# A change to a kernel

A Trainium2 kernel in raw Bass. Each change is traced through the code before it is run; then its result is given, and at the end why.

## The inputs

From the reference program:

~~~python
D_MODEL = 1024
BATCH = 1
SEQ = 1024
DEPTH = 1
DEC_BATCH = 8
DEC_SEQ = 8
PAST_LEN = 4096
PAGE_SIZE = 128
N_HEADS = 8
HEAD_DIM = 64
N_KV_HEADS = 2
GROUP = N_HEADS // N_KV_HEADS
ATTN_DIM = N_HEADS * HEAD_DIM
KV_DIM = N_KV_HEADS * HEAD_DIM
N_IDX_HEADS = 4
IDX_DIM = 64
TOPK_MAX = 256
CONV_DIM = D_MODEL - ATTN_DIM
CONV_WIDTH = 3
MIX_DIM = ATTN_DIM + CONV_DIM
D_FF = 2816
PLE_DIM = 256
ROPE_THETA = 10000.0
RMS_EPS = 1e-6
Q_BLOCK = 128
_SPLITS = (ATTN_DIM, KV_DIM, KV_DIM, N_IDX_HEADS * IDX_DIM, IDX_DIM, N_IDX_HEADS, CONV_DIM, CONV_DIM, CONV_DIM)
PROJ_DIM = ATTN_DIM + 2 * KV_DIM + N_IDX_HEADS * IDX_DIM + IDX_DIM + N_IDX_HEADS + 3 * CONV_DIM
kernel_name = 'hybrid_dsa_shortconv_macaron_step'
_drawn_inputs = setup_inputs
def setup_inputs(seed: int = 0) -> dict:
    key = jax.random.key(seed)
    ks = jax.random.split(key, 32)
    f32 = jnp.float32
    n_pages = PAST_LEN // PAGE_SIZE
    n_pool = (DEC_BATCH * n_pages * 5) // 4
    def nrm(k, shape, scale):
        return jax.random.normal(k, shape, f32) * scale
    def gain(k, shape):
        return 1.0 + 0.05 * jax.random.normal(k, shape, f32)
    page_table = jax.random.permutation(ks[0], n_pool)[:DEC_BATCH * n_pages].reshape(DEC_BATCH, n_pages).astype(jnp.int32)
    return {
        'x_prompt': nrm(ks[1], (BATCH, SEQ, D_MODEL), 1.0),
        'x_sample': nrm(ks[2], (DEC_BATCH, DEC_SEQ, D_MODEL), 1.0),
        'cache_k': nrm(ks[3], (DEPTH, n_pool, PAGE_SIZE, N_KV_HEADS, HEAD_DIM), 1.0),
        'cache_v': nrm(ks[4], (DEPTH, n_pool, PAGE_SIZE, N_KV_HEADS, HEAD_DIM), 1.0),
        'cache_idx_k': nrm(ks[5], (DEPTH, n_pool, PAGE_SIZE, IDX_DIM), 1.0),
        'state_conv': nrm(ks[6], (DEPTH, DEC_BATCH, CONV_WIDTH - 1, CONV_DIM), 1.0),
        'page_table': page_table,
        'p_prompt': nrm(ks[7], (DEPTH, BATCH, SEQ, PLE_DIM), 1.0),
        'p_sample': nrm(ks[8], (DEPTH, DEC_BATCH, DEC_SEQ, PLE_DIM), 1.0),
        'g_ffn1': gain(ks[9], (DEPTH, D_MODEL)),
        'w1_gate': nrm(ks[10], (DEPTH, D_MODEL, D_FF), D_MODEL ** -0.5),
        'w1_up': nrm(ks[11], (DEPTH, D_MODEL, D_FF), D_MODEL ** -0.5),
        'w1_down': nrm(ks[12], (DEPTH, D_FF, D_MODEL), D_FF ** -0.5),
        'g_mix': gain(ks[13], (DEPTH, D_MODEL)),
        'w_in': nrm(ks[14], (DEPTH, D_MODEL, PROJ_DIM), D_MODEL ** -0.5),
        'conv_w': nrm(ks[15], (DEPTH, CONV_WIDTH, CONV_DIM), CONV_WIDTH ** -0.5),
        'w_out': nrm(ks[16], (DEPTH, MIX_DIM, D_MODEL), MIX_DIM ** -0.5),
        'g_ffn2': gain(ks[17], (DEPTH, D_MODEL)),
        'w2_gate': nrm(ks[18], (DEPTH, D_MODEL, D_FF), D_MODEL ** -0.5),
        'w2_up': nrm(ks[19], (DEPTH, D_MODEL, D_FF), D_MODEL ** -0.5),
        'w2_down': nrm(ks[20], (DEPTH, D_FF, D_MODEL), D_FF ** -0.5),
        'g_ple': gain(ks[21], (DEPTH, D_MODEL)),
        'w_ple_gate': nrm(ks[22], (DEPTH, D_MODEL, D_MODEL), D_MODEL ** -0.5),
        'w_ple_proj': nrm(ks[23], (DEPTH, PLE_DIM, D_MODEL), PLE_DIM ** -0.5),
        'g_final': gain(ks[24], (D_MODEL,)),
    }
def setup_inputs(seed=0):
    import zlib
    import numpy as np
    out = dict(_drawn_inputs(seed))
    spreads = {}
    factors = {'g_ffn2': 3.735, 'g_ple': 7.362}
    for name, (base, spread) in spreads.items():
        noise = np.random.default_rng([zlib.crc32(name.encode()), seed]).standard_normal(out[name].shape)
        drawn = base * np.exp(spread * noise) if base else spread * noise
        out[name] = __import__('jax').numpy.asarray(drawn.astype(out[name].dtype))
    for name, factor in factors.items():
        out[name] = (out[name] * factor).astype(out[name].dtype)
    return out
~~~

## The kernel

This version passes the check below. Parts that the changes do not touch are left out, as marked.

~~~python
import numpy as np
import concourse.bass as bass
from concourse import mybir
from contextlib import ExitStack
f32, f32r, bf16, i32 = mybir.dt.float32, mybir.dt.float32r, mybir.dt.bfloat16, mybir.dt.int32
fp16 = mybir.dt.float16
ALU, ACT, AX = mybir.AluOpType, mybir.ActivationFunctionType, mybir.AxisListType
D, FF = 1024, 2816
SEQ, NB, DT = 1024, 8, 8
NS = NB * DT
T = SEQ + NS
KT, FT = D // 128, FF // 128
# ... lines 13 to 16 left out
TOPK = 256
HALF = PAST // 2
HW = HALF + DT
NEG = -3.0e38
OFF = -float(2 ** 100)
WIDTH = (576, 512)
BASE = (0, 576)
CHUNKS = ((0, 1), (2,))
CH = ((0, 288), (288, 288), (0, 512))
GROUP = (0, 0, 1)
BLOCKS = ((0, 1, 2, 3), (4, 5, 6, 7))
# ... lines 28 to 31 left out
T_IK, T_K, T_Q, T_V, T_CONV = 2, 3, 4, 8, 9
RING, PROD = 4, 3
K_RING, V_RING = 4, 8
DVE_LO = {4: 1, 7: 4}
POOL_LO = [kt for kt in range(KT) if kt not in DVE_LO.values()]
SEARCH = {"A": (2, 3), "B1": (4, 5), "B2": (6, 7)}
EARLY = 20
# ... lines 39 to 55 left out
def weave(main, groups, first=0, last=None):
# ... lines 57 to 66 left out
class Plan:
# ... lines 68 to 116 left out
    def out_proj(self, g):
        out = []
        for m in range(N_OUT):
            w = self.weight("ring", N_IN + m)
            for c in CHUNKS[g]:
                out += self.product("out", w, c, m) + [("sq", 2, c, m)]
        return out
    def embeds(self, g, rows):
        out = []
        for m in rows:
            w = self.weight("ring", N_IN + N_OUT + m)
            for c in CHUNKS[g]:
# ... lines 129 to 135 stand in the diff
        groups = []
        for s in range(len(units) + 2):
            now, one, two = [units[i] if 0 <= i < len(units) else None for i in (s, s - 1, s - 2)]
# ... lines 139 to 146 stand in the diff
    def samples(self):
        logits, slot, at = [], {}, {}
        for ch in range(16):
            for i in range(5 if ch % 4 == 3 else 4):
                slot["kq", ch, i] = len(logits)
                logits.append((ch, i))
        piece = lambda k: ("kq", *divmod(k, 4))
        put = lambda s, e: at.setdefault(s, []).append(e)
        for ch in range(16):
            n = 5 if ch % 4 == 3 else 4
            end = slot["kq", ch, n - 1]
            for i in range(n):
# ... lines 159 to 171 stand in the diff
            if k >= V_RING:
                s = max(s, slot[("vp", *divmod(k - V_RING, 4))])
            put(s, (5, ("kl", k)))
        groups = [[("kl", k)] for k in range(K_RING)] + [[("ks", 0, 0)]]
        for s in range(max(at) + 1):
            groups.append([e for rank, e in sorted(at.get(s, []), key=lambda a: a[0])])
        return groups
    def order(self):
        squares = lambda k, c: [[("sq", k, c, m)] for m in range(KT)]
        flat = lambda groups: [e for g in groups for e in g]
        ev = [("begin",)] + flat(squares(0, 0)) + [("weights",)] + self.norm(0, 0) + flat(squares(0, 1)) + self.norm(0, 1)
        first = self.two_chunks(0, range(FT))
        first = weave(first, [[("ga", i)] for i in range(NB * PAGES // 2)], 1, 140)
        ev += weave(first, squares(0, 2) + [[("sums", 0, 2)]], 20, 120)
        ev += self.down(0, PAIRS - 1, 0, 1)
        last = self.down(0, PAIRS - 1, 1, 1)
# ... lines 188 to 195 stand in the diff
        side += [[("bt", "A", j)] for j in range(27, 32)]
        side += [[("spread", 0, 2)] + [("scale", 0, 2, m) for m in range(4)], [("room", "A"), ("bties", 2)],
                 [("scale", 0, 2, m) for m in range(4, KT)], [("bties", 3)], [("vtr", 0)]]
        side += [[("st", j)] for j in range(8)]
        ev += weave(first, side, 13, None)
# ... lines 201 to 212 left out
        side = [[("iw", 1)]] + [[("isc", b, h, i) for i in range(len(idx_pieces(b)))] for b in BLOCKS[1] for h in range(4)]
# ... lines 214 to 217 left out
        side = [[("bt", "B1", j)] for j in range(EARLY, 32)] + [[("room", "B1")]] + [[("bties", b)] for b in SEARCH["B1"]]
# ... lines 219 to 226 left out
        side = squares(3, 0) + self.norm(3, 0, True) + squares(3, 1) + self.norm(3, 1, True) + [[("pe", 0)], [("pe", 1)]]
# ... lines 228 to 233 left out
        end = len(first) - 4
# ... lines 235 to 266 left out
    def n(self, kind, *key):
        return self.count[kind][key]
    def total(self, kind):
        return len(self.count.get(kind, ()))
    def number(self):
        self.ordered = {}
        def add(kind, *key):
            table = self.count.setdefault(kind, {})
            assert key not in table, (kind, key)
            table[key] = len(table) + 1
        for e in self.events:
            kind = e[0]
            if self.ends(e):
                name, w, c, key = self.products[e[1]]
                if name == "gate":
                    add("unit", *key, c)
                elif name == "in":
                    t, = key
                    if t < T_V:
                        add("in_act", e[1])
                        add("rope", t, c)
                        if t != T_IK:
                            add("in_dve", e[1])
                    elif t == T_V:
                        add("in_act", e[1])
                    else:
                        add(("in_act", "in_dve", "in_dve")[conv_part(t)[1]], e[1])
                        if conv_part(t)[1] == 2:
                            add("conv", conv_part(t)[0], c)
                elif name in ("out", "pg", "pj"):
                    add(name, *key, c)
            elif kind == "d":
# ... lines 299 to 318 left out
def program(nc, t_in, t_out, x_spill, idx_flat):
# ... lines 320 to 324 left out
    with ctx:
# ... lines 326 to 329 left out
        XA, XNA, XB, XNB, H, P, FREE = 63488, 81920, 118784, 135168, 167936, 180736, 197120
        ones = at("ones", [128, 128], f32, 0)
        ident = at("ident", [128, 2, 128], f32, 512)
# ... lines 333 to 338 left out
        iw = at("iw", [128, 9, 4], f32, 4416)
        bits = at("bits", [128, 32], i32, 4576)
        wgt = at("wgt", [128, 2, 128], f32, 4704)
        dg = at("dg", [128, 2, 128], f32, 4704)
        rstd = at("rstd", [128, 3, 2, 4], f32, 5728)
        small, small_i = at("small", [128, 64], f32, 5824), at("small_i", [128, 9], i32, 6080)
        carry = small[:, 0:8].rearrange("p (a b) -> p a b", b=2)
        mxr, nb, rs, ri = [small[:, 8 + 2 * j:10 + 2 * j] for j in range(4)]
        mx2, cnt, reached, room = small[:, 24:28].rearrange("p (a b) -> p a b", b=2), small[:, 28:36], small[:, 36:38], small[:, 38:40]
        s_reached, s_other, eps = small[:, 40:41], small[:, 41:42], small[:, 42:43]
        smx = small[:, 43:53].rearrange("p (a b) -> p a b", b=5)
# ... lines 350 to 356 stand in the diff
        lo = {("w", s): at(f"w_lo{s}", [128, KT, 128], f32r, 22528 + 4096 * s) for s in range(RING)}
        hi.update({("d", s): at(f"d_hi{s}", [128, KT, 128], f32r, 47104 + 4096 * s) for s in range(2)})
        lo.update({("d", s): at(f"d_lo{s}", [128, KT, 128], f32r, 55296 + 4096 * s) for s in range(2)})
        tb = [at(f"tb{i}", [128, WIDTH[0]], f32, 47104 + 2304 * i) for i in range(4)]
        rope = [at(f"rope{g}", [128, 2, WIDTH[g]], f32, 56320) for g in range(2)]
        x = [at("xa", [128, KT, WIDTH[0]], f32, XA), at("xb", [128, KT, WIDTH[1]], f32, XB)]
# ... lines 363 to 370 left out
        sq = [at(f"sq{s}", [128, 512], f32, FREE + 2048 * s) for s in range(3)]
        ssq = [at("ssq_a", [128, WIDTH[0]], f32, FREE + 6144), at("ssq_b", [128, WIDTH[1]], f32, FREE + 8448)]
# ... lines 373 to 432 left out
        ps = ctx.enter_context(nc.psum_tensor("ps", [128, 8, 512], f32))
# ... lines 434 to 437 left out
        own = lambda c: slice(CH[c][0], CH[c][0] + CH[c][1])
# ... lines 439 to 446 left out
        sq_done, ssq_done, sums_done, rms_done, recip_done = sem("sq_done"), sem("ssq_done"), sem("sums_done"), sem("rms_done"), sem("recip_done")
# ... lines 448 to 451 left out
        in_act, in_dve, rope_mul, rope_done = sem("in_act"), sem("in_dve"), sem("rope_mul"), sem("rope_done")
# ... lines 453 to 460 left out
        qk_done, smax_done, max_step, nb_done, exp_done, ri_done, dg_done = sem("qk_done"), sem("smax_done"), sem("max_step"), sem("nb_done"), sem("exp_done"), sem("ri_done"), sem("dg_done")
        tr_done, pt_done, pv_done, inv_done, o_done = sem("tr_done"), sem("pt_done"), sem("pv_done"), sem("inv_done"), sem("o_done")
# ... lines 463 to 470 left out
        def wait(eng, s, v):
            if v > 0:
                eng.wait_ge(s, v)
        def x_final(eng, k, c, m):
            if k == 0:
                eng.wait_ge(x_loaded[c][m // 4], 16)
            elif k in (1, 3):
                eng.wait_ge(acc_done, n("down", k // 2, PAIRS - 1, c, m))
            elif k == 2:
# ... lines 480 to 485 stand in the diff
            return slice(64 * (u % 2), 64 * (u % 2) + 64), u // 2
        unit_no = lambda b, r: 8 * b + r
        block = ctx.enter_context(nc.Block())
        @block.sync
        def _(sp):
# ... lines 491 to 504 left out
            def begin():
                dma(x[0][:, 0:4, own(0)], t_in["x_in"][:, 0:4, 0:CH[0][1]]).then_inc(x_loaded[0][0], 16)
                dma(consts[:, :], t_in["consts"]).then_inc(consts_loaded, 16)
                dma(ident[:, :, :], t_in["ident_tri"]).then_inc(consts_loaded, 16)
                load(0)
                load(1)
                dma(x[0][:, 0:4, own(1)], t_in["x_in"][:, 0:4, CH[1][0]:WIDTH[0]]).then_inc(x_loaded[1][0], 16)
# ... lines 512 to 560 left out
            def kv_load(k):
# ... lines 562 to 570 left out
                for b in range(2):
                    for r in range(2):
                        kt, vt, page = k_tile(k) + 2 * b + r, v_tile(k) + 2 * b + r, numbers[4 * (k % 4) + 2 * b + r]
# ... lines 574 to 580 left out
            def embed(g):
# ... lines 582 to 599 left out
        def _(pool):
# ... lines 601 to 609 left out
            def scale(k, c, m):
# ... lines 611 to 648 left out
            def keys(ch, i):
# ... lines 650 to 653 left out
            def mix(g):
                pool.wait_ge(mix_hi, 2 * g + 1)
                g_.tensor_tensor(xn_lo[g][:, 4:8, :], convf[g][:, :, :], xn_hi[g][:, 4:8, :].bitcast(f32), ALU.subtract).then_inc(mixc_ready, 1)
            def embed(g):
# ... lines 658 to 667 left out
        def _(act):
            A = nc.scalar.activation
            def begin():
                act.dma_start(x[0][:, 4:8, own(0)], t_in["x_in"][:, 4:8, 0:CH[0][1]]).then_inc(x_loaded[0][1], 16)
                act.dma_start(x[0][:, 4:8, own(1)], t_in["x_in"][:, 4:8, CH[1][0]:WIDTH[0]]).then_inc(x_loaded[1][1], 16)
                for dst, src in ((ptab[:, :], "page_table"), (conv_st[:, :, :, :], "conv_state"), (wgt[:, :, :], "wgt_sel"),
                                 (bits[:, :], "bits"), (sel_raw[:, :, :], "sel")):
                    act.dma_start(dst, t_in[src]).then_inc(rest_loaded, 16)
                for j in range(2):
                    act.dma_start(x[1][:, 4 * j:4 * j + 4, :], t_in["x_in"][:, 4 * j:4 * j + 4, BASE[1]:T]).then_inc(x_loaded[2][j], 16)
            def split(l):
# ... lines 679 to 683 left out
                elif name[0] == "d":
                    f, g, pair = name[1:4]
                    if pair:
                        act.wait_ge(down_done, n("down", f, pair - 1, CHUNKS[g][-1], KT - 1))
                    elif (f, g) != (0, 0):
                        act.wait_ge(down_done, n("down", *((f, PAIRS - 1, 1) if g else (f - 1, PAIRS - 1, 2)), KT - 1))
                    if pair == 0 and (f, g) in ((0, 1), (1, 0)):
                        side = 0 if f == 0 else 1
                        act.wait_ge(conv_done, n("conv", 3, CHUNKS[side][-1]))
                        act.wait_ge(k_stored, 16 * (side + 1))
                        act.wait_ge(k_ready, CHUNKS[side][-1] + 1)
                else:
                    act.wait_ge(down_done, n("down", 1, PAIRS - 1, 2, KT - 1))
                A(hi[slot][:, :, :], raw[l % 2][:, :, :], ACT.Copy).then_inc(hi_done, 1)
            def square(k, c, m):
                i = n("sq", k, c, m)
                g = GROUP[c]
                x_final(act, k, c, m)
# ... lines 702 to 708 stand in the diff
                A(sq[(k_ - 1) % 3][:, 0:CH[c][1]], x[g][:, m, own(c)], ACT.Square).then_inc(sq_done, 1)
            def sums(k, c):
                if (k, c) == (0, 2):
                    act.wait_ge(rest_loaded, 80)
                    A(sel[:, :, :].rearrange("p (a b) m -> p a (b m)", a=2), sel_raw[:, :, :], ACT.Copy).then_inc(sel_ready, 1)
                act.wait_ge(sums_done, n("sums", k, c))
                act.wait_ge(memset_done, 1)
                q = len(starts(CH[c][1]))
                A(rstd[:, c, 0, 0:q], ps[:, 7, 0:q], ACT.Sqrt, bias=eps[:, :], scale=1.0 / D).then_inc(rms_done, 1)
            def scale(k, c, m):
                if k < 4:
                    g = GROUP[c]
                    act.wait_ge(xnf_done, n("scale", k, c, m))
                    A(xn_hi[g][:, m, own(c)], xnf[g][:, m, own(c)], ACT.Copy).then_inc(xn_hi_done, 1)
            def product(pn, half):
# ... lines 724 to 727 left out
                if kind == "gate":
# ... lines 729 to 733 left out
                    A(silu[g][:, own(c)], z, ACT.Silu).then_inc(silu_done, 1)
                elif kind == "up":
# ... lines 736 to 738 left out
                    A(h_hi[g][h_at(c, j % 2)], z, ACT.Copy).then_inc(hhi_done, 1)
# ... lines 740 to 747 left out
            def projected(pn, t, c, g, z):
                o, k = CH[c]
                if t < T_V:
                    act.wait_ge(prod_done, pn + 1)
                    zt, swp = (tb[0], tb[1]) if t % 2 == 0 else (tb[2], tb[3])
# ... lines 753 to 779 left out
            def index_logits(b, h, i):
# ... lines 781 to 784 left out
                A(rl[group(b)][:, q % 2, 0:k], ps[:, 3 + q % 2, 0:k], ACT.Relu).then_inc(idx_relu, 1)
            def sample_logits(kc):
                k = 512 if kc < 8 else DT
                for gr in range(2):
                    act.wait_ge(si_mm, 2 * kc + gr + 1)
                    if gr == 0:
                        wait(act, si_w, kc - 1)
                    A(R[kc % 2][:, gr, 0:k], ps[:, (3, 5)[kc % 2] + gr, 0:k], ACT.Relu).then_inc(si_relu, 1)
            def sample_scores(kc):
                act.wait_ge(si_w, kc + 1)
                if kc == 0:
                    act.wait_ge(xnf_done, n("scale", 1, 1, KT - 1))
                half, o, k = (kc // 4, (kc % 4) * 512, 512) if kc < 8 else (1, HALF, DT)
                A(S0[64 * half:64 * half + 64, o:o + k], ps[64 * half:64 * half + 64, 7, 0:k], ACT.Copy).then_inc(si_evac, 1)
            def values(g):
                act.wait_ge(v_t, g + 1)
                A(V[:, 4 * g:4 * g + 4, :].rearrange("p a b -> p (a b)"), ps[:, 5, :], ACT.Copy).then_inc(v_copied, 1)
                if g == 0:
                    A(vn[:, :], ps[0:NS, 6, 0:128], ACT.Copy).then_inc(v_copied, 1)
            def queries(b):
                g = group(b)
                act.wait_ge(prod_done, last_in[g] + 1)
                act.wait_ge(rope_done, n("rope", T_V - 1, CHUNKS[g][-1]))
                if b - 2 in BLOCKS[g]:
                    act.wait_ge(qk_done, n("qk", b - 2, 7, len(qk_pieces(b - 2)) - 1))
                A(qb_hi[g][b % 2][:, :, :], attn[g][:, :, lcol(b):lcol(b) + 128], ACT.Copy).then_inc(q_hi_done, 1)
            def logits(b, r, i):
# ... lines 812 to 814 left out
                u, k = n("pv", b, r), 128 * (b + 1)
                act.wait_ge(nb_done, u)
                A(Sx[g][s][:, 0:k], Sx[g][s][:, 0:k], ACT.Exp, bias=nb[:, s:s + 1], scale=0.125, accum_out=rs[:, s:s + 1]).then_inc(exp_done, 1)
# ... lines 818 to 823 stand in the diff
            def keys(ch, i):
                k = n("ks", ch, i)
                s = (k - 1) % K_RING
# ... lines 827 to 829 left out
                else:
                    act.wait_ge(s_mm, n("kq", *divmod(k - 3, 4)))
                A(K_hi[(k - 1) % 2][:, :, :], kv_k[s], ACT.Copy).then_inc(K_hi_done, 1)
            def weights(ch):
# ... lines 834 to 836 left out
                A(Sa[ch % 2][:, 0:m], Sa[ch % 2][:, 0:m], ACT.Exp, bias=s_nb[:, p % 2, cc:cc + 1], scale=0.125, accum_out=s_l[:, p % 2, cc:cc + 1]).then_inc(s_exp, 1)
            def sample_transposed(ch, i):
                k = n("vt", ch, i)
                act.wait_ge(s_tr, k)
                wait(act, s_pv, k - 2)
                s = (k - 1) % 2
                if i < 4:
                    A(PTs[s][:, :, :].rearrange("p a b -> p (a b)"), ps[:, 6, 256 * s:256 * s + 256], ACT.Copy).then_inc(s_pt, 1)
                else:
                    A(PTs[s][0:NS, 0, :], ps[0:NS, 6, 256 * s:256 * s + 128], ACT.Copy).then_inc(s_pt, 1)
            def shares(p):
                act.wait_ge(s_lowest, p + 1)
                A(s_w[:, :], s_nb[:, p % 2, :], ACT.Exp, bias=s_low[:, :], scale=-1.0).then_inc(s_weight, 1)
            def mix(g):
# ... lines 851 to 854 left out
                A(xn_hi[g][:, 4:8, :], convf[g][:, :, :], ACT.Copy).then_inc(mix_hi, 1)
                A(xn_hi[g][:, 0:4, :], attn[g][:, :, :], ACT.Copy).then_inc(mix_hi, 1)
            def embed(g):
                act.wait_ge(pe_loaded[g], 32)
                for kt in range(2):
# ... lines 860 to 866 stand in the diff
        @block.vector
        def _(dve):
            v = nc.vector
# ... lines 870 to 876 left out
            def square(k, c, m):
                if m == 0:
                    return
                g, q = GROUP[c], n("ssq", k, c, m)
# ... lines 881 to 887 stand in the diff
                v.reciprocal(rstd[:, c, 1, 0:q], rstd[:, c, 0, 0:q]).then_inc(recip_done, 1)
            def spread(k, c):
                q = len(starts(CH[c][1]))
                dve.wait_ge(recip_done, n("sums", k, c))
                wait(dve, spread_done, n("spread", k, c) - 1)
                for j in range(q):
                    last = v.tensor_scalar(diag_of(k, c)[:, j, :], ident[:, 0, :], rstd[:, c, 1, j:j + 1], None, ALU.mult)
                last.then_inc(diag_done, 1)
            def scale(k, c, m):
                g = GROUP[c]
                dve.wait_ge(spread_done, n("spread", k, c))
                v.scalar_tensor_tensor(out=xnf[g][:, m, own(c)], in0=x[g][:, m, own(c)], scalar=gain(k, m),
                                       in1=ps[:, 6, 0:CH[c][1]], op0=ALU.mult, op1=ALU.mult).then_inc(xnf_done, 1)
                if k < 4 and m in DVE_LO:
                    kt = DVE_LO[m]
                    dve.wait_ge(xn_hi_done, n("xn_hi", k, c, kt))
                    v.tensor_tensor(xn_lo[g][:, kt, own(c)], xnf[g][:, kt, own(c)], xn_hi[g][:, kt, own(c)].bitcast(f32), ALU.subtract).then_inc(xn_dve, 1)
            def product(pn, half):
# ... lines 906 to 909 left out
                if kind == "up":
# ... lines 911 to 914 left out
                    v.tensor_tensor(z, silu[g][:, own(c)], z, ALU.mult).then_inc(hmul_done, 1)
                    dve.wait_ge(hhi_done, u)
                    v.tensor_tensor(h_lo[g][h_at(c, j % 2)], z, h_hi[g][h_at(c, j % 2)].bitcast(f32), ALU.subtract).then_inc(h_ready, 1)
                elif kind == "out":
# ... lines 919 to 921 left out
                    v.tensor_tensor(x[g][:, m, own(c)], z, x[g][:, m, own(c)], ALU.add).then_inc(wo_added, 1)
                elif kind == "pj":
# ... lines 924 to 926 left out
                    v.tensor_tensor(z, silu[g][:, own(c)], z, ALU.mult).then_inc(pmul_done, 1)
                    dve.wait_ge(pmul_done, n("pj", m, c))
                    v.tensor_tensor(x[g][:, m, own(c)], z, x[g][:, m, own(c)], ALU.add).then_inc(ple_done, 1)
# ... lines 930 to 934 left out
            def rotate(pn, t, c, g, z):
                zt, zs = (tb[0], tb[1]) if t % 2 == 0 else (tb[2], tb[3])
                cos, sin = rope[g][:, 0, own(c)], rope[g][:, 1, own(c)]
                o, k = CH[c]
# ... lines 939 to 941 left out
                    dve.wait_ge(k_ready, CHUNKS[g][-1] + 1)
                    dve.wait_ge(k_stored, 16 * (g + 1))
                if t == T_Q:
# ... lines 945 to 951 stand in the diff
                if t == T_IK:
                    first, at_ = FIRST[c], PPOS[c]
                    if c == 0:
                        v.tensor_tensor(ik_s[:, :], zt[:, 0:NS], zs[:, 0:NS], ALU.add)
# ... lines 956 to 962 stand in the diff
                    return
                if part == 2:
                    dve.wait_ge(prod_done, pn + 1)
                    dve.wait_ge(conv_summed, 4 * g + j + 1)
                    v.tensor_tensor(convf[g][:, j, own(c)], z, y[:, own(c)], ALU.mult).then_inc(in_dve, 1)
                    dve.drain().then_inc(conv_done, 1)
# ... lines 969 to 971 left out
                v.tensor_tensor(u[:, own(c)], z, C[:, own(c)], ALU.mult).then_inc(in_dve, 1)
                if c == 0:
                    return
                dve.wait_ge(in_dve, n("in_dve", pn))
# ... lines 976 to 997 left out
            def add(f, pair, c, q):
                g = GROUP[c]
                for m in (2 * q, 2 * q + 1):
                    i = n("down", f, pair, c, m)
                    dve.wait_ge(down_done, i)
                    v.scalar_tensor_tensor(out=x[g][:, m, own(c)], in0=ps[:, 3 + (i - 1) % 2, 0:CH[c][1]], scalar=0.5,
                                           in1=x[g][:, m, own(c)], op0=ALU.mult, op1=ALU.add).then_inc(acc_done, 1)
# ... lines 1005 to 1033 left out
            def index_scores(b, h, i):
# ... lines 1035 to 1038 left out
                wait(dve, idx_acc, q)
# ... lines 1040 to 1042 left out
                if h == 0:
                    v.tensor_scalar(s, r, iw[:, b, 0:1], None, ALU.mult).then_inc(idx_acc, 1)
                else:
                    v.scalar_tensor_tensor(out=s, in0=r, scalar=iw[:, b, h:h + 1], in1=s, op0=ALU.mult, op1=ALU.add).then_inc(idx_acc, 1)
# ... lines 1047 to 1053 left out
            def count(hit, blocks, level, op):
                for i, b in enumerate(blocks):
                    v.tensor_scalar(hit[b][:, :], sc(b), level[:, i:i + 1], None, op, ALU.add, accum_out=reached[:, i:i + 1])
            def threshold_bit(name, j):
                blocks = SEARCH[name]
                if j == 0:
                    v.memset(cand[:, :].bitcast(f32), 0.0)
                    dve.drain()
# ... lines 1062 to 1075 stand in the diff
                dve.drain()
                v.tensor_scalar(room[:, :], reached[:, :], -1.0, float(TOPK), ALU.mult, ALU.add)
                dve.drain()
            def choose(b):
                name, g = ("A" if b < 4 else "B1" if b < 6 else "B2"), group(b)
                i, k, s = SEARCH[name].index(b), 128 * (b + 1), sc(b)
                t = cand[:, :].bitcast(f32)[:, i:i + 1]
                e, ti = equal[g][:, 0:k], ties[g][:, 0:k]
                v.tensor_scalar(e, s, t, None, ALU.is_equal)
                dve.drain()
                v.tensor_tensor_scan(ti, e, e, 0.0, ALU.add, ALU.max)
                dve.drain()
                v.scalar_tensor_tensor(out=ti, in0=ti, scalar=room[:, i:i + 1], in1=e, op0=ALU.is_gt, op1=ALU.mult)
                dve.drain()
                v.scalar_tensor_tensor(out=s, in0=s, scalar=t, in1=ti, op0=ALU.is_lt, op1=ALU.add)
                dve.drain()
                v.tensor_scalar(s, s, OFF, None, ALU.mult)
                dve.drain()
            def sample_bit(j):
                if j == 0:
# ... lines 1096 to 1099 left out
                    dve.drain()
                v.tensor_scalar(s_hits[:, :], S0[:, :], s_cand[:, :].bitcast(f32), None, ALU.is_ge, ALU.add, accum_out=s_reached[:, :])
                if j < 31:
                    v.tensor_scalar(s_with_bit[:, :], s_cand[:, :], 1 << (30 - j), None, ALU.bitwise_xor)
                dve.drain()
# ... lines 1105 to 1114 stand in the diff
            def sample_choice(part):
                if part == 0:
                    dve.wait_ge(prod_done, last_in[0] + 1)
                    v.tensor_scalar(above[:, :], S0[:, :], tau, None, ALU.is_gt, ALU.add, accum_out=cnt[:, 0:1])
                    v.tensor_scalar(s_hits[:, :], S0[:, :], tau, None, ALU.is_equal, ALU.add, accum_out=cnt[:, 1:2])
                    dve.drain()
                elif part == 1:
# ... lines 1122 to 1126 left out
                    dve.drain()
                    v.tensor_scalar(cnt[:, 4:5], cnt[:, 0:1], cnt[:, 2:3], cnt[:, 3:4], ALU.add, ALU.add)
                    dve.drain()
                    v.tensor_scalar(cnt[:, 5:6], cnt[:, 4:5], -1.0, float(TOPK), ALU.mult, ALU.add)
                    dve.drain()
                else:
                    v.scalar_tensor_tensor(out=cum[:, :], in0=cum[:, :], scalar=cnt[:, 5:6], in1=s_hits[:, :], op0=ALU.is_le, op1=ALU.mult)
                    dve.drain()
                    v.tensor_tensor(above[:, :], above[:, :], cum[:, :], ALU.add)
                    dve.drain()
# ... lines 1137 to 1139 left out
                    dve.drain()
                    v.tensor_scalar(mask_new[64:128, :], new_f[64:128, :, :].rearrange("p a b -> p (a b)"), -1.0, -OFF, ALU.add, ALU.mult)
                    dve.drain().then_inc(smask_ready, 1)
            def logits(b, r, i):
# ... lines 1144 to 1151 left out
                v.tensor_tensor_reduce(out=Sx[g][s][:, o:o + k], in0=ps[:, 5, 0:k], in1=sc(b)[:, o:o + k],
                                       scale=1.0, scalar=NEG, op0=ALU.add, op1=ALU.max, accum_out=mx2[:, s, i:i + 1]).then_inc(smax_done, 1)
# ... lines 1154 to 1160 left out
                v.tensor_scalar(nb[:, s:s + 1], top, -0.125, None, ALU.mult).then_inc(nb_done, 1)
            def inverse(b, r, i):
                if i:
# ... lines 1164 to 1173 stand in the diff
                g, q, at_ = group(b), n("o", b, r), lcol(b)
                o = 256 * ((r // 2) % 2)
                dve.wait_ge(pv_done, n("pv", b, r))
                wait(dve, o_done, q - 1)
                v.tensor_copy(inv[g][:, :], ps[:, 7, o + 128:o + 256]).then_inc(inv_done, 1)
                dve.wait_ge(inv_done, q)
                v.tensor_tensor(attn[g][:, r // 2, at_:at_ + 128], ps[:, 7, o:o + 128], inv[g][:, :], ALU.mult).then_inc(o_done, 1)
            def sample_logits(ch, i):
# ... lines 1182 to 1185 left out
                if ch >= 2:
                    dve.wait_ge(s_tr, n("vt", ch - 2, min(i, 3)))
                v.tensor_scalar(Sa[ch % 2][:, 256 * i:256 * i + k], ps[:, 5, h:h + k], 1.0, None, ALU.mult, ALU.max, accum_out=smx[:, ch % 2, i:i + 1]).then_inc(s_evac, 1)
            def sample_max(ch):
                p, cc = divmod(ch, 4)
                i = 4 if cc == 3 else 3
                dve.wait_ge(s_evac, n("kq", ch, i))
                step(v.tensor_reduce(s_sum[:, :], smx[:, ch % 2, 0:i + 1], axis=AX.X, op=ALU.max), s_step)
                v.tensor_scalar(s_nb[:, p % 2, cc:cc + 1], s_sum[:, :], -0.125, None, ALU.mult).then_inc(s_nbias, 1)
# ... lines 1195 to 1203 stand in the diff
                step(v.reciprocal(s_inv[:, :], s_sum[:, :]), s_step)
                step(v.tensor_scalar(s_f[:, :], s_w[:, :], s_inv[:, :], None, ALU.mult), s_step)
# ... lines 1206 to 1211 stand in the diff
                dve.wait_ge(s_wide, p + 1)
                step(v.tensor_reduce(res[:, :], wide[:, :, :].rearrange("p a b -> p b a"), axis=AX.X, op=ALU.add), s_step)
                for b2 in range(2):
                    for h in range(2):
                        rows, cols, tok = slice(64 * h, 64 * h + 64), 64 * b2 + 32 * h, 16 * p + 8 * b2
                        last = v.tensor_copy(attn[0][rows, :, tok:tok + 8], res[rows, cols:cols + 32].rearrange("p (g t) -> p g t", t=DT))
                last.then_inc(s_o, 1)
            def mix(g):
                dve.wait_ge(mix_hi, 2 * g + 2)
                v.tensor_tensor(xn_lo[g][:, 0:4, :], attn[g][:, :, :], xn_hi[g][:, 0:4, :].bitcast(f32), ALU.subtract).then_inc(mixa_ready, 1)
# ... lines 1222 to 1228 stand in the diff
        @block.tensor
        def _(pe):
            mm = nc.tensor.matmul
# ... lines 1232 to 1245 left out
            def bank_free(pn):
                if pn < PROD:
                    return
                kind, w, c, key = products[pn - PROD]
                if kind == "gate":
                    pe.wait_ge(silu_done, n("unit", *key, c))
                elif kind == "up":
                    pe.wait_ge(h_ready, n("unit", *key, c))
                elif kind == "in":
                    for s, name in ((in_act, "in_act"), (in_dve, "in_dve")):
                        if (pn - PROD,) in plan.count[name]:
                            pe.wait_ge(s, n(name, pn - PROD))
                elif kind == "out":
                    pe.wait_ge(wo_added, n("out", *key, c))
                elif kind == "pg":
# ... lines 1261 to 1310 left out
            def sums(k, c):
# ... lines 1312 to 1321 left out
            def spread(k, c):
# ... lines 1323 to 1357 left out
            def sample_logits(kc):
# ... lines 1359 to 1464 left out
            def sample_values(ch, i):
                k = n("vp", ch, i)
                s = (k - 1) % 2
                end = 4 if ch % 4 == 3 else 3
# ... lines 1469 to 1497 left out
def kernel(**inputs):
# ... lines 1499 to 1507 left out
    q0, k0, v0, iq0, ik0, iw0, cb0, cc0, ch0, end = np.cumsum([0, 512, 128, 128, 256, 64, 4, 512, 512, 512])
# ... lines 1509 to 1526 left out
    ident = np.stack([np.eye(128), np.where(p[None, :] > p[:, None], NEG, 0)], 1).astype(np.float32)
# ... lines 1528 to 1536 left out
    rope = np.stack([np.cos(ang), np.sin(ang) * np.where(p % 64 < 32, -1, 1)[:, None].astype(np.float32)], 1).astype(np.float32)
# ... lines 1538 to 1568 left out
~~~

## The check

Each version is built for the chip and then run in the instruction-level simulator with its race detector on. The run must end, and the outputs must be finite and agree with the reference within bounds. A version can fail by a data race, a semaphore race, a deadlock, NaN or inf, wrong values, a read of memory that it has not written, or a refusal by the build. The simulator fills memory that was never written with NaN and refuses most reads of bytes that still belong to an earlier tile.

## Change 1, to the kernel above

~~~diff
--- before.py
+++ after.py
@@ -129,7 +129,7 @@
                 out += self.product("pg", w, c, m) + self.product("pj", None, c, m) + [("sq", 4, c, m)]
         return out
     def norm(self, k, c, apart=False):
-        groups = [[("sums", k, c)], [("spread", k, c)] + [("scale", k, c, m) for m in range(4)], [("scale", k, c, m) for m in range(4, KT)]]
+        groups = [[("sums", k, c)], [], [("spread", k, c)] + [("scale", k, c, m) for m in range(4)], [("scale", k, c, m) for m in range(4, KT)]]
         return groups if apart else [e for g in groups for e in g]
     def prompt(self, blocks):
         units = [(b, r) for b in blocks for r in range(8)]
@@ -139,8 +139,10 @@
             qk = [("qk", *now, i) for i in range(len(qk_pieces(now[0])))] if now else []
             tr = [("ptr", *one, i) for i in range(len(page_groups(one[0])))] if one else []
             pv = [("pv", *two)] if two else []
-            if now and now[1] == 0:
-                groups.append([("qb", now[0])])
+            if s == 0:
+                groups += [[("qb", now[0])], [], []]
+            elif now and now[1] == 4 and now[0] + 1 in blocks:
+                groups.append([("qb", now[0] + 1)])
             for i in range(max(len(qk), len(tr), 1)):
                 groups.append(qk[i:i + 1] + (pv if i == 0 else []) + tr[i:i + 1])
         return groups
@@ -159,13 +161,15 @@
                 s = slot["kq", ch, i]
                 put(s, (0, ("kq", ch, i)))
                 if i < 4 and (ch, i) != (15, 3):
-                    put(s, (4, ("ks", *divmod(4 * ch + i + 1, 4))))
+                    put(s, (-1, ("ks", *divmod(4 * ch + i + 1, 4))))
                 put(end + 1 + i, (3, ("vt", ch, i)))
                 put(end + 2 + i, (1, ("vp", ch, i)))
                 slot["vp", ch, i] = end + 2 + i
             put(end, (1, ("smax", ch)))
             put(end + 1 + n, (2, ("ov", ch)))
             if ch % 4 == 3:
+                put(end + 2, (5, ("vw", ch // 4)))
+                put(end + 3, (5, ("vf", ch // 4)))
                 put(end + 1 + n, (2.5, ("vo", ch // 4)))
         for k in range(K_RING, 64):
             s = slot[piece(k - K_RING)]
@@ -188,8 +192,8 @@
         ev += last[:6] + [("sums", 1, 0)] + last[6:] + [("spread", 1, 0)] + [("scale", 1, 0, m) for m in range(KT)]
         ev += [("spill", 0), ("rtab", 0), ("il", 0), ("il", 1)]
         first = weave(self.in_proj(0), self.norm(1, 1, True), 0, 2)
-        side = [[("iw", 0)], [("prep",), ("wm",)]] + [[("isc", 2, h, 0), ("isc", 2, h + 1, 0)] for h in (0, 2)]
-        side += [[("isc", 3, h, 0), ("isc", 3, h + 1, 0)] for h in (0, 2)] + [[("sil", 0)]]
+        side = [[("iw", 0)], [("prep",)]] + [[("isc", 2, h, 0), ("isc", 2, h + 1, 0)] for h in (0, 2)]
+        side += [[("isc", 3, h, 0), ("isc", 3, h + 1, 0)] for h in (0, 2)] + [[("wm",)], [("sil", 0)]]
         for kc in range(9):
             g = ([("sil", kc + 1)] if kc < 8 else []) + [("siw", kc)] + ([("il", kc + 2)] if kc + 2 < 8 else [])
             side.append(g + [("bt", "A", j) for j in range(3 * kc, 3 * kc + 3)])
@@ -350,7 +354,7 @@
         s_low, s_sum, s_inv = small[:, 53:54], small[:, 54:55], small[:, 55:56]
         s_nb, s_l = [small[:, o:o + 8].rearrange("p (a b) -> p a b", b=4) for o in (16, 56)]
         s_w, s_f = small[:, 28:32], small[:, 32:36]
-        cand, with_bit, drop = [small_i[:, 2 * j:2 * j + 2] for j in range(3)]
+        cand, drop = [small_i[:, 2 * j:2 * j + 2] for j in range(2)]
         s_cand, s_with_bit, s_drop = [small_i[:, 6 + j:7 + j] for j in range(3)]
         raw = [at(f"raw{s}", [128, KT, 128], f32, 38912 + 4096 * s) for s in range(2)]
         hi = {("w", s): at(f"w_hi{s}", [128, KT, 128], f32r, 6144 + 4096 * s) for s in range(RING)}
@@ -480,6 +484,8 @@
                 eng.wait_ge(wo_added, n("out", m, c))
             else:
                 eng.wait_ge(ple_done, n("pj", m, c))
+        def in_psum(k, c):
+            return (k, c) not in ((1, 2), (2, 1), (4, 0), (4, 1))
         def diag_of(k, c):
             return diag_h if (k, c) == (0, 2) else diag_free
         def q_rows(u):
@@ -702,7 +708,9 @@
                 if m == 0:
                     if k:
                         wait(act, sums_done, n("sums", k - 1, c))
-                    A(ssq[g][:, own(c)], x[g][:, m, own(c)], ACT.Square).then_inc(sq_done, 1)
+                    if in_psum(k, c):
+                        wait(act, ssq_done, n("ssq", k, c, 1) - 1)
+                    A(ps[:, 5, 0:CH[c][1]] if in_psum(k, c) else ssq[g][:, own(c)], x[g][:, m, own(c)], ACT.Square).then_inc(sq_done, 1)
                     return
                 k_ = n("ssq", k, c, m)
                 wait(act, ssq_done, k_ - 3)
@@ -818,6 +826,11 @@
             def transposed(b, r, i):
                 g = group(b)
                 o, k = page_groups(b)[i]
+                if i == 0:
+                    u = n("pv", b, r)
+                    act.wait_ge(ri_done, u)
+                    wait(act, pv_done, u - 2)
+                    A(dg[:, r % 2, :], ident[:, 0, :], ACT.Copy, scale=ri[:, r % 2:r % 2 + 1]).then_inc(dg_done, 1)
                 act.wait_ge(tr_done, n("ptr", b, r, i))
                 wait(act, pv_done, n("pv", b, r) - 2)
                 A(PT[g][r % 2][:, o:o + k, :].rearrange("p a b -> p (a b)"), ps[:, 6, 0:128 * k], ACT.Copy).then_inc(pt_done, 1)
@@ -860,7 +873,7 @@
                     A(pe_hi[g][kt][:, :], pe_raw[g][kt][:, :], ACT.Copy).then_inc(pe_hi_done, 1)
             does = {"begin": begin, "sp": split, "sq": square, "sums": sums, "scale": scale, "p": product, "isc": index_logits,
                     "sil": sample_logits, "siw": sample_scores, "vtr": values, "qb": queries, "qk": logits, "ptr": transposed,
-                    "ks": keys, "smax": weights, "vt": sample_transposed, "vo": shares, "mix": mix, "pe": embed}
+                    "ks": keys, "smax": weights, "vt": sample_transposed, "vw": shares, "mix": mix, "pe": embed}
             for e in events:
                 if e[0] in does:
                     does[e[0]](*e[1:])
@@ -881,7 +894,8 @@
                 dve.wait_ge(sq_done, n("sq", k, c, m))
                 if m > 1:
                     dve.wait_ge(ssq_done, n("ssq", k, c, m - 1))
-                v.tensor_tensor(ssq[g][:, own(c)], ssq[g][:, own(c)], sq[(q - 1) % 3][:, 0:CH[c][1]], ALU.add).then_inc(ssq_done, 1)
+                so_far = ps[:, 5, 0:CH[c][1]] if in_psum(k, c) else ssq[g][:, own(c)]
+                v.tensor_tensor(so_far if m < KT - 1 else ssq[g][:, own(c)], so_far, sq[(q - 1) % 3][:, 0:CH[c][1]], ALU.add).then_inc(ssq_done, 1)
             def sums(k, c):
                 q = len(starts(CH[c][1]))
                 dve.wait_ge(rms_done, n("sums", k, c))
@@ -945,7 +959,7 @@
                     dve.wait_ge(x_spilled[g], 16)
                 dve.wait_ge(in_act, n("in_act", pn))
                 if t != T_IK:
-                    v.tensor_tensor(zt[:, own(c)], z, cos, ALU.mult).then_inc(in_dve, 1)
+                    v.tensor_tensor(z, z, cos, ALU.mult)
                 else:
                     v.tensor_tensor(zt[:, own(c)], zt[:, own(c)], cos, ALU.mult)
                 step(v.tensor_tensor(zs[:, own(c)], zs[:, own(c)], sin, ALU.mult), rope_mul)
@@ -956,7 +970,7 @@
                     v.tensor_tensor(ikT[:, at_:at_ + k - first], zt[:, o + first:o + k], zs[:, o + first:o + k], ALU.add).then_inc(rope_done, 1)
                 else:
                     dst = iqT[g][:, t, own(c)] if t < T_IK else zt[:, own(c)] if t == T_K else attn[g][:, t - T_Q, own(c)]
-                    v.tensor_tensor(dst, zt[:, own(c)], zs[:, own(c)], ALU.add).then_inc(rope_done, 1)
+                    v.tensor_tensor(dst, z, zs[:, own(c)], ALU.add).then_inc(rope_done, 1)
             def convolve(pn, j, part, c, g, z):
                 C, u, y = tb[0], tb[1], tb[2]
                 if part == 0:
@@ -1062,14 +1076,12 @@
                 if name == "B1" and j == EARLY or name == "B2" and j == 0:
                     dve.wait_ge(prod_done, last_in[1] + 1)
                 count(hits if name != "B1" else early_hits if j < EARLY else late_hits, blocks, cand[:, :].bitcast(f32), ALU.is_ge)
-                if j < 31:
-                    v.tensor_scalar(with_bit[:, :], cand[:, :], 1 << (30 - j), None, ALU.bitwise_xor)
-                dve.drain()
-                v.tensor_scalar(drop[:, :], reached[:, :], TOPK - 0.5, 1.0 if j else -1.0, ALU.is_lt, ALU.mult)
                 dve.drain()
                 for i in range(2):
-                    v.tensor_scalar(cand[:, i:i + 1], drop[:, i:i + 1], 31 - j if j else 0, (with_bit if j < 31 else cand)[:, i:i + 1],
-                                    ALU.logical_shift_left, ALU.bitwise_xor)
+                    v.tensor_scalar(drop[:, i:i + 1], reached[:, i:i + 1], TOPK - 0.5, float(2 ** (31 - j)) if j else -1.0, ALU.is_lt, ALU.mult)
+                dve.drain()
+                for i in range(2):
+                    v.tensor_scalar(cand[:, i:i + 1], drop[:, i:i + 1], 1 << (30 - j) if j < 31 else 0, cand[:, i:i + 1], ALU.bitwise_xor, ALU.bitwise_xor)
                 dve.drain()
             def places_left(name):
                 count(late_hits if name == "B1" else hits, SEARCH[name], cand[:, :].bitcast(f32), ALU.is_gt)
@@ -1105,10 +1117,11 @@
                 v.tensor_copy(s_other[0:64, :], s_reached[64:128, :])
                 v.tensor_copy(s_other[64:128, :], s_reached[0:64, :])
                 dve.drain()
-                v.tensor_scalar(s_other[:, :], s_other[:, :], s_reached[:, :], None, ALU.add)
+                v.tensor_scalar(s_drop[:, :], s_other[:, :], s_reached[:, :], TOPK - 0.5, ALU.add, ALU.is_lt)
                 dve.drain()
-                v.tensor_scalar(s_drop[:, :], s_other[:, :], TOPK - 0.5, 1.0 if j else -1.0, ALU.is_lt, ALU.mult)
-                dve.drain()
+                if j == 0:
+                    v.tensor_scalar(s_drop[:, :], s_drop[:, :], -1.0, None, ALU.mult)
+                    dve.drain()
                 v.tensor_scalar(s_cand[:, :], s_drop[:, :], 31 - j if j else 0, (s_with_bit if j < 31 else s_cand)[:, :], ALU.logical_shift_left, ALU.bitwise_xor)
                 dve.drain()
             tau = s_cand[:, :].bitcast(f32)
@@ -1164,10 +1177,8 @@
                     return
                 s, u = r % 2, n("pv", b, r)
                 dve.wait_ge(exp_done, u)
+                wait(dve, dg_done, u - 2)
                 v.reciprocal(ri[:, s:s + 1], rs[:, s:s + 1]).then_inc(ri_done, 1)
-                dve.wait_ge(ri_done, u)
-                wait(dve, pv_done, u - 2)
-                v.tensor_scalar(dg[:, s, :], ident[:, 0, :], ri[:, s:s + 1], None, ALU.mult).then_inc(dg_done, 1)
             def attended(b, r):
                 if r % 2 == 0:
                     return
@@ -1195,9 +1206,10 @@
             def sample_part(ch):
                 dve.wait_ge(s_pv, n("vp", ch, 4 if ch % 4 == 3 else 3))
                 v.tensor_copy(Oc[:, ch % 4, :], ps[:, 7, 0:128]).then_inc(s_ov, 1)
-            def sample_out(p):
+            def sample_lowest(p):
                 dve.wait_ge(s_nbias, 4 * p + 4)
                 v.tensor_reduce(s_low[:, :], s_nb[:, p % 2, :], axis=AX.X, op=ALU.min).then_inc(s_lowest, 1)
+            def sample_shares(p):
                 dve.wait_ge(s_weight, p + 1)
                 step(v.tensor_tensor(s_f[:, :], s_w[:, :], s_l[:, p % 2, :], ALU.mult), s_step)
                 step(v.tensor_reduce(s_sum[:, :], s_f[:, :], axis=AX.X, op=ALU.add), s_step)
@@ -1206,6 +1218,7 @@
                 for k in range(4):
                     last = v.tensor_scalar(diag_s[:, k, :], ident[:, 0, :], s_f[:, k:k + 1], None, ALU.mult)
                 last.then_inc(s_diag, 1)
+            def sample_out(p):
                 dve.wait_ge(s_spread, p + 1)
                 dve.wait_ge(s_ov, 4 * p + 4)
                 v.tensor_tensor(wide[:, :, :], Oc[:, :, :], ps[:, 6, :].rearrange("p (a b) -> p a b", a=4), ALU.mult).then_inc(s_wide, 1)
@@ -1222,7 +1235,7 @@
             does = {"begin": begin, "sq": square, "sums": sums, "spread": spread, "scale": scale, "p": product, "d": add,
                     "iw": head_weights, "prep": prepare, "wm": head_matrix, "isc": index_scores, "bt": threshold_bit,
                     "room": places_left, "bties": choose, "st": sample_bit, "sties": sample_choice, "qk": logits, "ptr": inverse,
-                    "pv": attended, "kq": sample_logits, "smax": sample_max, "ov": sample_part, "vo": sample_out, "mix": mix}
+                    "pv": attended, "kq": sample_logits, "smax": sample_max, "ov": sample_part, "vw": sample_lowest, "vf": sample_shares, "vo": sample_out, "mix": mix}
             for e in events:
                 if e[0] in does:
                     does[e[0]](*e[1:])
~~~

### Trace

1. The diff, in order.
- `norm`: an empty group goes between `("sums")` and `("spread")`.
- `prompt`: `("qb")` is issued earlier, at unit 4 of the previous block.
- `samples`: rank of `ks` goes from 4 to -1. New events `vw` and `vf` go at `end + 2` and `end + 3`.
- `order`: `("wm",)` moves behind the `isc` events of blocks 2 and 3.
- `small_i`: `with_bit` is removed and `drop` moves to columns 2:4.
- `in_psum`, ACT and DVE `square`: partial sums of squares move to `ps[:, 5]` for most (k, c).
- ACT `transposed`: it now builds `dg` and increments `dg_done`. DVE `inverse` drops that work.
- `rotate`: the cosine product is written in place in `z` (PSUM), its `.then_inc(in_dve, 1)` is gone, and the final add reads `z`.
- `threshold_bit`, `sample_bit`: the bit arithmetic is regrouped.
- `sample_out`: it is split into `sample_lowest`, `sample_shares` and `sample_out`. ACT `shares` moves to `vw`.

2. `norm`. Flattened, the empty list adds no event. With `apart=True` it adds one slot of distance. Order within the norm stays sums, spread, scale. Closed by `[e for g in groups for e in g]`.

3. `square` in bank 5, first trip k=0, c=0. ACT m=0 writes `ps[:, 5, 0:288]`, with a wait value of n(ssq,0,0,1)-1 = 0. DVE m=1 waits `sq_done`, adds PSUM plus `sq[0]` and writes PSUM. At m=7 it writes `ssq[g]` in SBUF. There is one PSUM input per instruction, and fp32 is written, both of which are legal. For c=1, m=0 the wait is n(ssq,0,1,1)-1 = 7, so all seven adds of chunk 0 are complete before bank 5 is rewritten.
Can two chains interleave in bank 5? In `out_proj(0)` the loop `for c in CHUNKS[g]` sits inside m, so (2,0) and (2,1) interleave. (2,1) is excluded by `in_psum`, and both (4,0) and (4,1) are excluded too. The order inside `down` is left out, so the (1,0)/(1,1) case is not decided by printed lines.

4. `threshold_bit`. At j=0, cand = 0 and `drop` = 0 or -1. The new cand is drop ^ 2^30 ^ 0, the same as before. At j=1, `drop` = 2^30 when the count is short, which removes the bit set at j=0, and 2^29 is xored in. At j=31, `drop` = 2^0 and the immediate is 0. All factors are powers of two, so the float to int32 conversion is exact. Drains separate count, drop and cand. `with_bit` has no printed reader left. Equivalent.

5. `sample_bit`. add then `is_lt` gives 0 or 1 in `s_drop`. At j=0 it is negated, with a drain on each side. The shift by 31-j follows as before. Equivalent.

6. `rotate` and its semaphore. Before, for every rotated tile except `T_IK`, `v.tensor_tensor(zt[:, own(c)], z, cos, ALU.mult).then_inc(in_dve, 1)` gave one increment. After, `v.tensor_tensor(z, z, cos, ALU.mult)` gives none. The other instructions increment `rope_mul` (through `step`) and `rope_done`. Does the numbering follow? `number` still runs `add("rope", t, c)` and then `if t != T_IK: add("in_dve", e[1])`, and the diff has no hunk there. Each product of t = 0, 1, 3, 4, 5, 6, 7 is still numbered in `in_dve`, with two chunks in group 0, so 14 numbers have no increment behind them.

7. Could an elided line supply the missing increments? Elided lines are the same in both versions. In the passing version, `number` adds one `in_dve` count per such product and the printed multiply gives exactly one increment. The new version has one fewer per product than whatever the old one had. A surplus from elsewhere would have let the old `bank_free` pass early, so it is not a sensible source.

8. Who waits? `bank_free(pn)` takes product pn-3. For kind "in" it runs, for each of `in_act` and `in_dve`, `if (pn - PROD,) in plan.count[name]: pe.wait_ge(s, n(name, pn - PROD))`. Suppose the first non-`T_IK` rotation is product q, with in_dve number 1. PE at product q+3 waits `in_dve >= 1`. If q+1 and q+2 are also rotations, nothing raises it: DVE has finished q through q+2 and can only wait for q+3, and PE does not issue q+3. That is a cycle.
The tile order of `in_proj` is left out, so a convolution product between them could raise the value once. The shortage only grows, however: after r rotations the semaphore stands r below its numbering.

9. The DVE side shows the same without the order. In `convolve`, `v.tensor_tensor(u[:, own(c)], z, C[:, own(c)], ALU.mult).then_inc(in_dve, 1)` is followed, for c not 0, by `dve.wait_ge(in_dve, n("in_dve", pn))`. Only this queue's own earlier DVE increments can meet it. With r rotations numbered ahead, the value reaches n - r. For any r >= 1 the DVE stops itself. The printed `last_in` and `T_V` uses place q, k and iq tiles in the same projection, so either this wait or `bank_free` hangs within `in_proj(0)`, or at the latest in group 1.

10. Is data damaged in `rotate` before the stop? `dve.wait_ge(in_act, n("in_act", pn))` orders the in-place write of `z` after ACT's reads of the bank. The final add follows `step(..., rope_mul)` on the same queue, whose multiply comes after the `z` multiply. PE cannot overwrite the bank, since its wait never passes. No earlier race is seen here.

11. `dg` on ACT. `act.wait_ge(ri_done, u)` covers the reciprocal, and `wait(act, pv_done, u - 2)` covers PE's use of the slot. On DVE, `wait(dve, dg_done, u - 2)` protects `ri[:, s]` from being rewritten before ACT has read it. `dg` aliases `wgt` at 4704. `wm` now runs later, but is still in the side list ahead of `sil`, before any `ptr`. This closes.

12. Samples. `vw` at end+2 comes after `smax` at end, and `vf` after `vw`. ACT's `shares` waits `s_lowest`, and DVE `sample_shares` waits `s_weight`. The PE lines that use `diag_s` are left out. `ks` moved ahead of `kq` still waits for `n("kq", *divmod(k - 3, 4))`, an earlier piece. All of this is later in time than step 9.

13. Weighing. The missing `in_dve` increment is certain under any schedule. The consumer waits remain in `bank_free` and `convolve`, and the numbering still counts the products. The bank 5 chains of k = 0 and k = 1 run earlier; the ones printed are ordered, and what remains there is only unseen `down` order. The forecast is a deadlock in the input projection, with PE in `bank_free` or DVE in `convolve` waiting on `in_dve`.

Verdict before the run: it deadlocks (chance of passing: 3 in 100).

### Result

The version deadlocked.

~~~text
DeadlockException: Deadlock detected!
simulate(): machine quiescent with 68 timeline(s) still parked — deadlock:
  core 0 I-13962: parked on SemWait { wait: SyncWait { sync_type: semaphore, id: 139, ant_name: Some("in_act"), wait_mode: sem_ge_imm, wait_value: Some(4), wait_reg: None }, receive_overhead_ns: 7 }
  core 0 I-22416: parked on SemWait { wait: SyncWait { sync_type: semaphore, id: 140, ant_name: Some("in_dve"), wait_mode: sem_ge_imm, wait_value: Some(1), wait_reg: None }, receive_overhead_ns: 29 }
[cut]
~~~

## Trying a fix

Trace steps 6 and 8 found it. The parked wait for `in_dve` at 1 is `bank_free`'s; the one for `in_act` at 4 is `rotate`'s, likely for the product PE withholds. The missing increment must follow the last read of `z`, now the final add. The message is cut.

~~~diff
--- before.py
+++ after.py
@@ -972,4 +972,5 @@
                     dst = iqT[g][:, t, own(c)] if t < T_IK else zt[:, own(c)] if t == T_K else attn[g][:, t - T_Q, own(c)]
                     v.tensor_tensor(dst, z, zs[:, own(c)], ALU.add).then_inc(rope_done, 1)
+                    dve.drain().then_inc(in_dve, 1)
             def convolve(pn, j, part, c, g, z):
                 C, u, y = tb[0], tb[1], tb[2]
~~~

Each rotation outside `T_IK` again gives one `in_dve` increment, so `bank_free` and `convolve` meet their numbers. The drain places it after the add has read `z`, and `convolve` already signals `conv_done` that way. The in-place multiply stays. The remaining risk is a fault this hang hid: bank 5 shared by the running squares and its other users, or the reordered sample events. The printed waits there look sound. Chance of passing: 82 in 100.

The patched version deadlocked.

~~~text
DeadlockException: Deadlock detected!
simulate(): machine quiescent with 56 timeline(s) still parked — deadlock:
  core 0 I-11272: parked on SemWait { wait: SyncWait { sync_type: semaphore, id: 122, ant_name: Some("ssq_done"), wait_mode: sem_ge_imm, wait_value: Some(42), wait_reg: None }, receive_overhead_ns: 8 }
  core 0 I-11274: parked on DeviceAcquire { device: Engine { engine: Activation, component: WAIT_STAGE }, role: OTHER, parts: DeviceParts { mask: 65535, mode: 0 } }
  core 0 I-15906: parked on SemWait { wait: SyncWait { sync_type: semaphore, id: 121, ant_name: Some("sq_done"), wait_mode: sem_ge_imm, wait_value: Some(43), wait_reg: None }, receive_overhead_ns: 7 }
  core 0 I-15908: parked on DeviceAcquire { device: Engine { engine: DVE, component: WAIT_STAGE }, role: OTHER, parts: DeviceParts { mask: 65535, mode: 0 } }
[cut]
~~~

### A second try, on top of the first

The first fault is gone; a second now shows. ACT is parked on `ssq_done` at 42, DVE on `sq_done` at 43; the rest is cut. A chain has eight squares and seven adds, so five chains give 40 and 35. The numbers fit squares 41, 42, 43 as one chain's m=0, another's m=0, the latter's m=1. The `n("ssq", k, c, 1) - 1` of the chain at square 41 counts all seven adds 36 to 42 of the other, whose squares stand behind it in ACT's queue. Likely the chains are (1, 2) and (2, 0), of which `in_psum` keeps only (2, 0) in bank 5. The new wait set it off. It must count only adds placed before this square. Returning (2, 0) to `ssq` removes its wait and any bank overlap.

~~~diff
--- before.py
+++ after.py
@@ -486,5 +486,5 @@
                 eng.wait_ge(ple_done, n("pj", m, c))
         def in_psum(k, c):
-            return (k, c) not in ((1, 2), (2, 1), (4, 0), (4, 1))
+            return (k, c) not in ((1, 2), (2, 0), (2, 1), (4, 0), (4, 1))
         def diag_of(k, c):
             return diag_h if (k, c) == (0, 2) else diag_free
@@ -710,5 +710,5 @@
                         wait(act, sums_done, n("sums", k - 1, c))
                     if in_psum(k, c):
-                        wait(act, ssq_done, n("ssq", k, c, 1) - 1)
+                        wait(act, ssq_done, sum(e[2] > 0 for e, i in plan.count["sq"].items() if i < n("sq", k, c, 0)))
                     A(ps[:, 5, 0:CH[c][1]] if in_psum(k, c) else ssq[g][:, own(c)], x[g][:, m, own(c)], ACT.Square).then_inc(sq_done, 1)
                     return
~~~

The count now takes in only adds whose squares precede this one, so ACT cannot wait on work behind it, and every earlier bank 5 chain is still finished. For chains that do not interleave the number is unchanged. Chain (2, 0) uses `ssq` as in the passing kernel. Remaining risks are a left-out user of bank 5 meeting a later chain, overlapping later chains, and the reordered sample work, which this run may not have reached. Chance of passing: 72 in 100.

The patched version passed the check.

The pass confirms that no hang hides behind the first two. It proves neither the exclusion of (2, 0) nor the new count alone, and the patched version was not run on a chip. Together the two patches cure both faults, but the last one gives up bank 5 for (2, 0). That choice, and naming (1, 2) and (2, 0), guessed at left-out lines. "The printed waits there look sound" was false: `n("ssq", k, c, 1) - 1` hung. The new count takes in the earlier adds of every chain, where those up to the end of the last bank 5 chain suffice. "every earlier bank 5 chain is still finished" holds only where all its squares stand ahead.

## Why change 1 failed

A wait value needs that many increments to come, and none of them may depend on work queued behind the wait. Both halves come from the code.

For `in_dve`, the deleted `.then_inc` had met the first half: it stood on the last read of `z`, so it both matched `number` and freed the bank. Now the last add reads `z`, so the signal belongs after that add.

For `ssq_done`, the second half decides. The number of a chain's m = 1 add also counts adds of another chain that are numbered between its m = 0 and m = 1 squares. Their squares stand later in ACT's own queue, so the wait holds back what would meet it. Before the change the m = 0 square had no such wait: it wrote `ssq[g]`, and each chunk had its own columns there.

A chip would hang on either: the Trainium skill's page on debugging hangs names unsatisfiable semaphore waits as a cause. Neither was run on one.

The trace in hindsight. Steps 6 and 8 decided the first hang, and they hold. The count of 14 holds too: seven tiles t = 0, 1, 3, 4, 5, 6, 7 over two chunks.

The first result settles step 8's doubt about a convolution product raising the value once: the semaphore had not reached 1. It also leaves the `convolve` wait of step 9 as a later hang, not the first one.

Step 3 checked the new wait of `square` only for chains that follow one another, and asked of interleaved chains only whether they share bank 5. A chain outside the bank counts in `ssq_done` as well, so excluding it from `in_psum` does not keep it out of the wait value. The run after the first try showed that hang.

Step 13 therefore went too far in calling unseen `down` order all that remained there. `ps[:, 5]` also serves `logits`, `values` and the sample logits, which the trace did not check. The patched version passed with them as they stand.

Which two chains met in the second hang was never printed. The numbers of the second message fit (1, 2) and (2, 0), but the pass does not prove that pair.

To carry over. When an edit deletes a `.then_inc` and moves the last read of a PSUM bank to a later instruction, check that each numbered increment still exists and follows the new last read. When it adds a wait on a running count, check that nothing counted depends on work behind the wait in the same queue.
